# A change to a kernel

A Trainium2 kernel in raw Bass. Each change is traced through the code before it is run; then its result is given, and at the end why.

## The inputs

From the reference program:

~~~python
D_MODEL = 1024
BATCH = 1
SEQ = 512
DEPTH = 1
EPS = 1e-6
D_FF = 2816
N_MOD = 9
GLA_HEADS = 4
GLA_DK = D_MODEL // 2
GLA_DV = D_MODEL
GLA_HK = GLA_DK // GLA_HEADS
GLA_HV = GLA_DV // GLA_HEADS
GLA_RANK = 16
GLA_TAU = 16.0
GLA_CHUNK = 64
FOX_HEADS = 16
FOX_HD = D_MODEL // FOX_HEADS
FOX_W = FOX_HEADS * FOX_HD
Q_BLOCK = 128
SPLITS = (GLA_DK, GLA_DK, GLA_DV, GLA_RANK, GLA_DV, FOX_W, FOX_W, FOX_W, FOX_HEADS, D_MODEL, D_MODEL)
IN_COLS = 2 * GLA_DK + 2 * GLA_DV + GLA_RANK + 3 * FOX_W + FOX_HEADS + 2 * D_MODEL
NSA_HEADS = 8
NSA_GROUPS = 2
NSA_HPG = NSA_HEADS // NSA_GROUPS
NSA_DH = 64
CMP_STRIDE = 16
CMP_LEN = 2 * CMP_STRIDE
CMP_HIDDEN = 128
SEL_BLOCK = 64
SEL_TOPK = 16
WINDOW = 512
NSA_QBLOCK = 64
FORCE_BONUS = 1e4
RET_HEADS = 8
RET_DK = 64
RET_DV = 64
RET_CHUNK = 128
ROPE_BASE = 10000.0
NEG = -1e30
NSA_QW = NSA_HEADS * NSA_DH
NSA_KVW = NSA_GROUPS * NSA_DH
RET_QW = RET_HEADS * RET_DK
RET_VW = RET_HEADS * RET_DV
IN_W = sum(IN_WIDTHS)
def setup_inputs(seed=0):
    out = dict(first_inputs(seed))
    for name, value in second_inputs(seed + 1).items():
        if name != "x":
            out[name + "_2"] = value
    return out
def setup_inputs(seed=0):
    import zlib
    import numpy as np
    out = dict(_drawn_inputs(seed))
    spreads = {}
    factors = {'g_post': 2.71,
     'b_a': 4.386,
     'b_f': 56.464,
     'g_gla': 4.439,
     'ada_b_2': 4.115,
     'norm1_w_2': 6.657,
     'norm2_w_2': 5.734,
     'cmp_k_pe_2': 25.947,
     'cmp_v_pe_2': 38.864,
     'ret_norm_w_2': 27.466,
     'norm3_w_2': 23.212,
     'final_norm_w_2': 8.629}
    for name, (base, spread) in spreads.items():
        noise = np.random.default_rng([zlib.crc32(name.encode()), seed]).standard_normal(out[name].shape)
        drawn = base * np.exp(spread * noise) if base else spread * noise
        out[name] = __import__('jax').numpy.asarray(drawn.astype(out[name].dtype))
    for name, factor in factors.items():
        out[name] = (out[name] * factor).astype(out[name].dtype)
    return out
~~~

## The kernel

This version passes the check below. Parts that the changes do not touch are left out, as marked.

~~~python
from contextlib import ExitStack
import numpy as np
import concourse.bass as bass
from concourse import mybir
ALU = mybir.AluOpType
ACT = mybir.ActivationFunctionType
AX = mybir.AxisListType
F32 = mybir.dt.float32
F32R = mybir.dt.float32r
BF16 = mybir.dt.bfloat16
P = 128
D = 1024
T = 512
# ... lines 14 to 22 left out
NC = T // 16 - 1
LEVELS = (128, 64, 32, 16, 8, 4, 2)
# ... lines 25 to 71 left out
        self.engine, self.sem, self.base, self.k, self.per, self.i = engine, sem, 0, 0, 0, 0
# ... lines 73 to 108 left out
    k, before = turn(c), c
# ... lines 110 to 112 left out
def build(nc, A, stages=STAGES, last=True):
    phases, n_slabs = plan(stages)
    ds = bass.ds
    with ExitStack() as ctx:
        def sem(name):
            return ctx.enter_context(nc.semaphore(name))
        cursor = [nc.sbuf_base + (-nc.sbuf_base) % 64]
        def sb(name, shape, dt=F32):
            size = int(np.prod(shape[1:])) * {BF16: 2}.get(dt, 4)
            if size >= 1024:
                cursor[0] += -cursor[0] % 512
            t = nc.alloc_sbuf_tensor_at(name, shape, dt, offset=cursor[0])
            cursor[0] += size + (-size) % 64
            assert cursor[0] <= nc.sbuf_usable_end, (name, cursor[0] - nc.sbuf_usable_end)
            return t
# ... lines 128 to 143 left out
        cursor[0] = h_at
# ... lines 145 to 158 left out
        ssacc_at = cursor[0]
        ssacc = sb("ssacc", [P, T])
        sq = sb("sq", [P, 2, T])
        rstd_at = cursor[0]
        rstd = sb("rstd", [P, T])
        end = cursor[0]
        fkl = []
        for z, at in enumerate((ssacc_at, rstd_at)):
            cursor[0] = at
            fkl.append(sb(f"fk_lo_{'ab'[z]}", [P, T], F32R))
        cursor[0] = end
# ... lines 170 to 172 left out
        cursor[0] = silu_at
# ... lines 174 to 187 left out
        cursor[0] = shared
# ... lines 189 to 191 left out
        cursor[0] = shared
# ... lines 193 to 198 left out
        cs = sb("cs", [P, T])
# ... lines 200 to 218 left out
        gla_at, cursor[0] = cursor[0], oal_at + (KT - HG) * T * 4
        lax = sb("lax", [P, HG, T])
        cursor[0] = gla_at
# ... lines 222 to 225 left out
        cursor[0] = ob_at
# ... lines 227 to 232 left out
        fneg = (fneg0, sq)
        pb = sb("pb", [P, 4, T])
        pt = sb("pt", [P, 2, TT, T])
        cursor[0] = wa2_at
# ... lines 237 to 241 left out
        cursor[0] = att_at
        mg = sb("mg", [P, KT, T])
        sga1 = sb("sga1", [P, T])
        mt = sb("mt", [P, 2, T])
        cursor[0] = shared
# ... lines 247 to 252 stand in the diff
        orl = sb("or_lo", [P, NP, T], F32R)
        gates_at = cursor[0]
# ... lines 255 to 257 left out
        cursor[0] = gates_at
        w1 = sb("w1", [P, 2, 16, P])
        cursor[0] = m2_at
        kss = [sb(f"ks_{z}", [P, T], F32R) for z in "ab"]
        kws = [sb(f"kw_{z}", [P, T], F32R) for z in "ab"]
        ksl = [sb(f"ks_lo_{z}", [P, T], F32R) for z in "ab"]
        kwl = [sb("kw_lo_a", [P, T], F32R), kwl_b]
# ... lines 265 to 271 stand in the diff
        cmask = sb("cmask", [P, TT, NC])
        cvalid = sb("cvalid", [P, TT])
        loop_at = cursor[0]
# ... lines 275 to 281 left out
        cursor[0] = loop_at
# ... lines 283 to 286 left out
        nnm = sb("nnm", [P, 16])
        nrs = sb("nrs", [P, 16])
        nri = sb("nri", [P, 16])
# ... lines 290 to 296 stand in the diff
        rqkh = sb("rqk_hi", [P, 2, T], F32R)
        rqkl = sb("rqk_lo", [P, 2, T], F32R)
# ... lines 299 to 305 stand in the diff
        rad = sb("rad", [P, 4, T])
# ... lines 307 to 312 stand in the diff
        cursor[0] = m2_at
        mh2 = sb("m2_hi", [P, KT, T], F32R)
        ml2 = sb("m2_lo", [P, KT, T], F32R)
# ... lines 316 to 319 left out
        ST, SC2, TP, OV = (ctx.enter_context(nc.psum_tensor(f"bank{b}", [P, T], F32)) for b in range(4, 8))
        SC = [SC0, SC1]
        TB = [TP, ST]
# ... lines 323 to 332 left out
        def halves(h):
            return slice(HALF * h, HALF * (h + 1))
        def head_at(a):
            return slice(64 * a, 64 * (a + 1))
        def scratch(n):
            return (SC0, OV)[n % 2][:, 0:HALF]
        def squared(t):
            return (SC0, OV)[t % 2][:]
# ... lines 341 to 375 left out
        f_qh, n_kh, n_qh, n_pv = sem("f_qh"), sem("n_kh"), sem("n_qh"), sem("n_pv")
        r_qkh, r_qkl = sem("r_qkh"), sem("r_qkl")
        p_sum, p_hi, p_lo = sem("p_sum"), sem("p_hi"), sem("p_lo")
# ... lines 379 to 389 stand in the diff
        def lin(c, n=0, i=0):
            return c + n * i if n else c
        def stage_of(kind, n):
            return STAGES.index((kind, n))
        heads = {}
        for _, _, m, _ in phases:
            heads[m], heads[m + 1] = SC2, TP
# ... lines 397 to 403 left out
        def _(sp):
            W = A["slabs"]
            def first_slabs(*cs):
                for c in cs:
# ... lines 408 to 427 left out
            for kind, first, _, _ in phases[1:] + [("end", n_slabs, 0, 0)]:
# ... lines 429 to 445 left out
                if kind == "mix1":
                    for dst, name in ((lmask, "lmask"), (segm, "segm")):
                        sp.dma_start(dst[:], A[name]).then_inc(m1_in, 16)
                if kind == "mix2":
                    for dst, name in ((w1, "w1"), (w2, "w2"), (cpe, "cpe"), (causal, "causal"), (cmask, "cmask"), (cvalid, "cvalid")):
                        sp.dma_start(dst[:], A[name]).then_inc(m2_in, 16)
# ... lines 452 to 460 left out
        def _(pool):
            def low(c, n=0, i=0):
                s = slot(c)
                pool.wait_ge(hi_done, lin(order(c, n) + 1, n, i))
                nc.gpsimd.tensor_tensor(wl[s][:], raw[s][:], wh[s][:], ALU.subtract).then_inc(lo_done, 1)
            def h_low(p, half):
                hc, done = halves(half), 16 * p + 8 * half
                for n in range(KT):
                    pool.wait_ge(hh_done, done + n + 1)
                    nc.gpsimd.tensor_tensor(hl[:, n, hc], xr[:, n, hc], hh[:, n, hc], ALU.subtract).then_inc(h_done, 1)
            pool.wait_ge(lo_done, AHEAD + len(ONCE))
            at = AHEAD + len(ONCE)
            for b, (_, first, _, _) in enumerate(phases[1:] + [("end", n_slabs, 0, 0)], 1):
# ... lines 474 to 491 left out
        def _(act):
            chain = Chain(act, act_chain)
            def high(c, n=0, i=0):
# ... lines 495 to 498 left out
                nc.scalar.activation(wh[s][:], raw[s][:], ACT.Copy).then_inc(hi_done, 1)
# ... lines 500 to 510 left out
            def root(dst, src):
                nc.scalar.activation(dst, src, ACT.Sqrt, scale=1.0 / D, bias=epsc[:, 0:1]).then_inc(std_done, 1)
            def std(b, half):
# ... lines 514 to 529 left out
            def out_tiles(b, c, m, per, late=()):
                nxt = c + KT * per
                table(ACT.Sqrt)
                for t in range(PLAIN[b]):
# ... lines 534 to 538 left out
                    if TWO[b]:
# ... lines 540 to 545 left out
                        nc.scalar.activation(squared(t) if t else ssacc[:], src, ACT.Square).then_inc(sq_done, 1)
                        if t < len(late):
                            ada_load(late[t])
                    else:
# ... lines 550 to 552 left out
                        nc.scalar.activation(sq[:, t % 2] if t else ssacc[:], x[:, t], ACT.Square).then_inc(sq_done, 1)
                if per > 1:
                    high(nxt)
            def out_halves(b, c, m, half):
                hc, t0, bk = halves(half), PLAIN[b], acc[(m + PLAIN[b] + half) % 2]
                if not TWO[b]:
# ... lines 559 to 561 left out
                    for t in range(t0, KT):
                        nc.scalar.activation(sq[:, t % 2, hc], x[:, t, hc], ACT.Square).then_inc(sqh_done, 1)
# ... lines 564 to 568 left out
                for t in range(t0, KT):
                    src = bk[:, halves(t - t0)]
                    act.wait_ge(ssadd, SSADD[b] + t - 1)
                    nc.scalar.activation(sq[:, t % 2, hc], src, ACT.Square).then_inc(sqh_done, 1)
# ... lines 573 to 635 left out
            def leave(dst, m, func=ACT.Copy, **kw):
                nc.scalar.activation(dst, bank(m)[:], func, **kw).then_inc(acc_free[m % 2], 1)
            def leave_turned(dst, m):
# ... lines 639 to 641 left out
                nc.scalar.activation(out[:, :, 1], src[:, :, 1, ::-1], ACT.Copy).then_inc(acc_free[m % 2], 1)
            def mix1(c, m, _):
                act.wait_ge(slab_done, c)
                step(c, ahead=False)
                nc.scalar.activation(nar[:], bank(m)[0:48, :], ACT.Copy).then_inc(acc_free[m % 2], 1)
# ... lines 647 to 649 left out
                def logits(h):
                    act.wait_ge(la_ready, h + 1)
                    b = COLS["b_a"] + h
                    nc.scalar.activation(lax[:, h], (SC0, SC1, OV, ST)[h][:], ACT.Identity, bias=cols[:, b:b + 1]).then_inc(la_x, 1)
# ... lines 654 to 722 left out
            def gla_exponentials(i, levels=range(len(LEVELS))):
# ... lines 724 to 731 left out
                for t in range(TT):
                    tile_cs = cs[:, P * t:P * (t + 1)]
                    ins = nc.scalar.activation(ek[:, P * t:P * (t + 1)], tile_cs[:, ::-1] if t % 2 else tile_cs, ACT.Exp, scale=-1.0,
                                               bias=cs[:, P * t + P - 1:P * t + P])
# ... lines 736 to 747 left out
            def gla_head(c, m, i, ahead, values=(0, 1)):
# ... lines 749 to 755 left out
                nc.scalar.activation(ac0[:], SC2[:], ACT.Copy).then_inc(g_cross_out, 1)
                act.wait_ge(g_cross, 2 * i + 2)
                nc.scalar.activation(ac1[:], ST[:, 0:2 * P], ACT.Copy).then_inc(g_cross_out, 1)
# ... lines 759 to 763 left out
                nc.scalar.activation(osq[:, 0], OV[:], ACT.Square).then_inc(g_osq, 1)
                nc.scalar.activation(osq[:, 1], TP[:], ACT.Square).then_inc(g_osq, 1)
# ... lines 766 to 778 left out
                for e in range(2):
                    act.wait_ge(g_gated, 2 * i + e + 1)
                    nc.scalar.activation(oah[:, ds(2 * i + e, 1)].rearrange("p a t -> p (a t)"), og[:, e], ACT.Copy)\
# ... lines 782 to 790 left out
            def fox_step(c, m, z, i, u):
                step(c + z, 4, i)
                if z == 0:
                    for a in range(2):
                        ins = nc.scalar.activation(fqs[a][head_at(a), u], acc[m % 2][head_at(a)], ACT.Copy, scale=0.125)
                    ins.then_inc(f_qh, 1)
                elif z == 1:
                    for a in range(2):
                        nc.scalar.activation(fks[a][head_at(a), u], acc[(m + 1) % 2][head_at(a)], ACT.Copy)
                    for a in range(2):
                        ins = nc.scalar.activation(fks[a][head_at(1 - a), u], acc[(m + 1) % 2][head_at(a)], ACT.Copy)
# ... lines 802 to 807 left out
            def fox_pair(c, m, i, u, slabs):
# ... lines 809 to 813 left out
                def turned(j):
                    a, t = j % 2, j // 2
                    act.wait_ge(f_t, 8 * i + j + 1)
                    nc.scalar.activation(pt[:, a, 0:t + 1, P * t:P * (t + 1)],
                                         TB[a][:, 0:P * (t + 1)].rearrange("p (k q) -> p k q", q=P), ACT.Copy).then_inc(f_te, 1)
# ... lines 819 to 840 left out
                nc.scalar.activation(obh[:, ds(i, 1)].rearrange("p a t -> p (a t)"), OV[:], ACT.Copy).then_inc(f_hi, 1)
            def mix2(c, m, _):
                for u, dst in enumerate((craw[:, 0], craw[:, 1], kss, vst[:, 0], kws, vst[:, 1])):
                    step(c + u, ahead=u > 0)
                    if u in (2, 4):
                        for a in range(2):
                            ins = nc.scalar.activation(dst[a][head_at(a)], acc[(m + u) % 2][head_at(a)], ACT.Copy)
                        ins.then_inc(n_kh, 1)
                    else:
                        leave(dst, m + u)
                    if u in (3, 5):
                        act.wait_ge(n_kh, (u - 1) // 2)
                        for a in range(2):
                            keys = (kss, kws)[u // 4][a]
                            nc.scalar.activation(keys[head_at(1 - a)], keys[head_at(a)], ACT.Copy)
                step(c + 6)
                nc.scalar.activation(gt24[:], acc[(m + 6) % 2][0:24, :], ACT.Sigmoid).then_inc(acc_free[(m + 6) % 2], 1)
                for kv in range(2):
                    act.wait_ge(n_hid, kv + 1)
                    nc.scalar.activation(chid[:, kv, :, 0:NC], (SC0, SC2)[kv][:, 0:2 * NC].rearrange("p (g n) -> p g n", g=2), ACT.Silu)\
                        .then_inc(n_act, 1)
                act.wait_ge(n_cw, 1)
# ... lines 863 to 869 stand in the diff
                nsa_query(m)
                with act.Fori(0, NP - 1) as i:
                    nsa_pair(c, m, i, 4)
                nsa_pair(c, m, NP - 1, 3)
# ... lines 874 to 880 stand in the diff
                    ret_step(c, m, z, 0)
                ret_rounded(0)
                ret_step(c, m, 3, 0)
# ... lines 884 to 894 left out
                for j in range(KT):
# ... lines 896 to 899 left out
                    nc.scalar.activation(mh2[:, j], mt2[:, j % 2], ACT.Copy).then_inc(q_hi, 1)
# ... lines 901 to 904 left out
            def nsa_query(m):
                nc.scalar.activation(nq[:], acc[m % 2][:], ACT.Copy, scale=0.125).then_inc(n_qh, 1)
                for a in range(2):
                    ins = nc.scalar.activation(nqs[a][head_at(a)], acc[m % 2][head_at(a)], ACT.Copy, scale=0.125)
                ins.then_inc(n_qh, 1)
            def nsa_pair(c, m, i, slabs):
# ... lines 911 to 915 left out
                def turned(j):
# ... lines 917 to 920 left out
                    nc.scalar.activation(npt[:, j % 2, 0:t + 1, P * t:P * (t + 1)],
                                         TB[j % 2][:, 0:P * (t + 1)].rearrange("p (k q) -> p k q", q=P), ACT.Copy).then_inc(n_te, 1)
                act.wait_ge(n_cd, i + 1)
                nc.scalar.activation(cb[:, :, 0:NC], cb[:, :, 0:NC], ACT.Exp).then_inc(n_ce, 1)
                for b in range(8 + 1):
# ... lines 926 to 931 left out
                        turned(2 * b - 2)
                    if b:
# ... lines 934 to 940 stand in the diff
                        leave(sga2[:, ds(2 * i + u, 1)].rearrange("p a t -> p (a t)"), m + 1 + u)
                    if b == (7 if slabs == 4 else 6):
# ... lines 943 to 950 left out
                nc.scalar.activation(onh[:, ds(i, 1)].rearrange("p a t -> p (a t)"), OV[:], ACT.Copy).then_inc(n_hi, 1)
            def decays(i):
                return A["rdec"][ds(2 * i, 2)].rearrange("a p t -> p a t")
            def ret_step(c, m, z, i):
# ... lines 955 to 958 left out
                elif z < 3:
                    act.wait_ge(r_qk, 2 * i)
                    src, scale = acc[(m + z) % 2], (1.0, 0.125)[z - 1]
                    nc.scalar.activation(rqr[:, z - 1], src[:], ACT.Copy, scale=scale)
                    for at in range(0, P, 32):
                        turn_at = at + (32 if at % 64 == 0 else -32)
                        ins = nc.scalar.activation(rtmp[at:at + 32, z - 1], src[turn_at:turn_at + 32], ACT.Copy,
# ... lines 966 to 969 left out
            def ret_rounded(i):
                for z in range(2):
                    act.wait_ge(r_qk, 2 * i + z + 1)
                    nc.scalar.activation(rqkh[:, z], rqk[:, z], ACT.Copy).then_inc(r_qkh, 1)
            def ret_high(i):
                act.wait_ge(r_g, i + 1)
                nc.scalar.activation(orh[:, ds(i, 1)].rearrange("p a t -> p (a t)"), rout[:], ACT.Copy).then_inc(r_hi, 1)
            def ret_pair(c, m, i, last_pair, behind):
# ... lines 978 to 983 left out
                among(0)
                if not last_pair:
# ... lines 986 to 991 stand in the diff
                nc.scalar.activation(ro[:], OV[:], ACT.Copy).then_inc(r_ro, 1)
                among(1)
                act.wait_ge(r_var, i + 1)
                nc.scalar.activation(rstd[:], TP[:], ACT.Sqrt, bias=epsc[:, 0:1]).then_inc(r_std, 1)
# ... lines 996 to 1005 left out
            for n in range(0, KT, 2):
                act.wait_ge(x_in[n // 2], 16)
                nc.scalar.activation(y[:, n], x[:, n], ACT.Square).then_inc(sx_done, 1)
            act.wait_ge(x_std, 1)
            nc.scalar.activation(silu_c[:, 0, 0:T], SC0, ACT.Copy)
            nc.scalar.activation(silu_c[:, 0, T:D], OV[:], ACT.Copy).then_inc(silu_c_done, 1)
# ... lines 1012 to 1016 left out
            nc.scalar.activation(rstd[:], SC1, ACT.Copy).then_inc(x_std, 1)
            high(1)
            for n in range(KT):
# ... lines 1020 to 1025 left out
                nc.scalar.activation((SC0, OV)[n % 2][:], xr[:, n], ACT.Identity, bias=bias, scale=scale).then_inc(u_done, 2)
# ... lines 1027 to 1036 left out
        def _(dve):
# ... lines 1038 to 1060 left out
            def norm_h(p, half, ev, rows):
# ... lines 1062 to 1067 left out
                for pair in range(0, KT, 2):
# ... lines 1069 to 1072 left out
                    for n in (pair, pair + 1):
                        dve.wait_ge(hh_done, done + n + 1)
                        V.scalar_tensor_tensor(hl[:, n, hc], scratch(n), mod[:, b, 24 * v + n:24 * v + n + 1], hh[:, n, hc],
                                               ALU.add, ALU.subtract).then_inc(h_done, 1)
# ... lines 1077 to 1129 left out
            def out_tiles(b, c, m, per, pieces=()):
# ... lines 1131 to 1134 left out
                for t in range(PLAIN[b]):
# ... lines 1136 to 1155 left out
                    if t:
# ... lines 1157 to 1159 left out
                        V.tensor_tensor(ssacc[:], ssacc[:], sq[:, t % 2], ALU.add).then_inc(ssadd, 1)
# ... lines 1161 to 1200 left out
            def ffn(c, m, f):
                def unit(c, m, n, i, j, pieces, b):
# ... lines 1203 to 1212 left out
                    V.tensor_tensor(act_l[:, ds(j, 1)].rearrange("p a t -> p (a t)"), prod[:],
                                    act_h[:, ds(j, 1)].rearrange("p a t -> p (a t)"), ALU.subtract).then_inc(prodlo, 1)
# ... lines 1215 to 1233 left out
            def mix1(c, m, _):
# ... lines 1235 to 1285 left out
                with dve.Fori(0, KT // 2) as i:
                    for u in range(2):
# ... lines 1288 to 1297 left out
                        V.tensor_tensor(flat(oal), mt[:, u], flat(oah), ALU.subtract).then_inc(p_lo, 1)
# ... lines 1299 to 1302 left out
            def gla_distances(i):
# ... lines 1304 to 1308 left out
                for l, b in enumerate(LEVELS):
# ... lines 1310 to 1315 left out
                    V.tensor_tensor(keys[:, :, :, h:], ref[:, :, n:][:, :, ::-1].to_broadcast([P, 2, n, h]),
                                    cv[:, :, n:, :h][:, :, ::-1, ::-1], ALU.subtract).then_inc(g_lev_diff, 1)
            def gla_head(c, m, i, ahead, then=()):
# ... lines 1319 to 1334 left out
                def values():
                    for e in range(2):
                        dve.wait_ge(g_vT, 2 * i + e + 1)
                        V.tensor_copy(vtok[:, :, P * e:P * (e + 1)], (TP, OV)[e][:].rearrange("p (k q) -> p k q", q=P)).then_inc(g_vtok, 1)
# ... lines 1339 to 1355 left out
                for w in range(2):
                    own = ident[:, ::-1] if w else ident[:]
                    ins = V.tensor_tensor(adiag[:].rearrange("p (u w) q -> p u w q", w=2)[:, :, w],
                                          SC0.rearrange("p (u w q) -> p u w q", w=2, q=P)[:, :, w],
                                          own.rearrange("p (o q) -> p o q", o=1).to_broadcast([P, 2, P]), ALU.mult)
# ... lines 1361 to 1387 left out
                for e in range(2):
                    ins = V.scalar_tensor_tensor(og[:, e], (OV, TP)[e][:], cols[:, gain + e:gain + e + 1], rstd[:], ALU.mult, ALU.mult)
# ... lines 1390 to 1396 left out
            def gla_low(i):
                dve.wait_ge(g_gated, 2 * i + 2)
                for e in range(2):
                    dve.wait_ge(g_hi, 2 * i + e + 1)
                    j = ds(2 * i + e, 1)
                    V.tensor_tensor(oal[:, j].rearrange("p a t -> p (a t)"), og[:, e],
                                    oah[:, j].rearrange("p a t -> p (a t)"), ALU.subtract).then_inc(g_lo, 1)
            def fox_low(m, z, i, u):
                dve.wait_ge(f_qh, 2 * i + z + 1)
                if z == 0:
                    for a in range(2):
                        ins = V.scalar_tensor_tensor(fqs[a][head_at(1 - a), u], acc[m % 2][head_at(a)], 0.125,
                                                     fqs[a][head_at(a), u], ALU.mult, ALU.subtract)
                    ins.then_inc(acc_free[m % 2], 1)
                else:
                    for a in range(2):
                        ins = V.tensor_tensor(fkl[a][head_at(a)], acc[(m + 1) % 2][head_at(a)], fks[a][head_at(a), u], ALU.subtract)
                    ins.then_inc(acc_free[(m + 1) % 2], 1)
            def fox_pair(m, i, u, ahead):
                dve.wait_ge(fneg_in, 16 * i + 16)
                dve.wait_ge(m1_in, 48)
                for t in range(TT):
# ... lines 1419 to 1437 left out
                    if t == 0:
                        dve.wait_ge(f_vT, i + 1)
                        V.tensor_copy(fvtok[:], SC2[:].rearrange("p (k q) -> p k q", q=P)).then_inc(f_vtok, 1)
# ... lines 1441 to 1444 left out
                V.tensor_tensor(obl[:, j].rearrange("p a t -> p (a t)"), OV[:], obh[:, j].rearrange("p a t -> p (a t)"),
                                ALU.subtract).then_inc(f_lo, 1)
            def mix2(c, m, _):
                dve.wait_ge(n_kh, 1)
                for a in range(2):
                    ins = V.tensor_tensor(ksl[a][head_at(a)], bank(m + 2)[head_at(a)], kss[a][head_at(a)], ALU.subtract)
# ... lines 1451 to 1457 stand in the diff
                for kv in range(2):
                    tile_evacuated(dve, m + kv)
# ... lines 1460 to 1466 left out
                for a in range(2):
                    ins = V.tensor_tensor(kwl[a][head_at(a)], acc[m % 2][head_at(a)], kws[a][head_at(a)], ALU.subtract)
                ins.then_inc(acc_free[m % 2], 1)
                for z, dst in enumerate((vstok, vwtok)):
                    dve.wait_ge(n_vT, z + 1)
                    V.tensor_copy(dst[:], SC[z][:].rearrange("p (k q) -> p k q", q=P)).then_inc(n_vtok, 1)
# ... lines 1473 to 1478 stand in the diff
                with dve.Fori(0, NP - 1) as i:
                    chain.enter(i, NSA_LINKS)
                    nsa_pair(c, m, i, True)
                chain.leave(NP - 1)
# ... lines 1483 to 1488 stand in the diff
                ret_low(0)
                ret_pair(c, m, 0, True, False)
# ... lines 1491 to 1504 left out
                def mixed_low(j):
                    dve.wait_ge(q_sum, j + 1)
                    dve.wait_ge(q_hi, j + 1)
                    V.tensor_tensor(ml2[:, j], mt2[:, j % 2], mh2[:, j], ALU.subtract).then_inc(q_lo, 1)
# ... lines 1509 to 1526 left out
            def nsa_low(m, i):
                dve.wait_ge(n_qh, 2 * i + 2)
                for a in range(2):
                    ins = V.scalar_tensor_tensor(nqs[a][head_at(1 - a)], acc[m % 2][head_at(a)], 0.125, nqs[a][head_at(a)],
                                                 ALU.mult, ALU.subtract)
                ins.then_inc(acc_free[m % 2], 1)
            def nsa_pair(c, m, i, ahead):
# ... lines 1534 to 1541 left out
                dve.wait_ge(n_cs, i + 1)
                dve.wait_ge(n_ct, i)
                for a in range(2):
                    ins = V.tensor_tensor(cb[:].rearrange("p (t a) j -> p t a j", a=2)[:, :, a, 0:NC],
                                          (SC2, TP)[a][:, 0:32 * TT].rearrange("p (t j) -> p t j", j=32)[:, :, 0:NC], cmask[:], ALU.add)
                chain.link(ins)
                chain.link(V.tensor_reduce(cm[:], valid, AX.X, ALU.max))
                V.tensor_tensor(valid, valid, per_score(cm[:]), ALU.subtract).then_inc(n_cd, 1)
                for b in range(8):
                    t = b % 4
                    w = P * (t + 1)
                    for a in range(2):
                        n = 2 * b + a
                        dve.wait_ge(n_s, 16 * i + n + 1)
                        if n >= 4:
                            dve.wait_ge(n_t, 16 * i + n - 3)
                        holds_waits(n)
# ... lines 1559 to 1564 stand in the diff
                        chain.link(V.reciprocal(nri[:, n:n + 1], nrs[:, n:n + 1]))
                        V.tensor_scalar(npb[:, n % 4, 0:w], npb[:, n % 4, 0:w], nri[:, n:n + 1],
                                        gcur[:, a, 1 + b // 4, t:t + 1], ALU.mult, ALU.mult).then_inc(n_p, 1)
                    if b == 0:
                        dve.wait_ge(n_ce, i + 1)
# ... lines 1570 to 1575 left out
                        V.tensor_tensor(valid, valid, per_score(csum[:]), ALU.mult).then_inc(n_cp, 1)
# ... lines 1577 to 1580 left out
                V.tensor_tensor(onl[:, j].rearrange("p a t -> p (a t)"), OV[:], onh[:, j].rearrange("p a t -> p (a t)"),
                                ALU.subtract).then_inc(n_lo, 1)
            def ret_values(i):
                dve.wait_ge(r_vT, i + 1)
                heads_of = SC2[:].rearrange("p (j d) -> p j d", d=64)
# ... lines 1586 to 1589 left out
            def ret_turned(z, m, i, per=0, at=0):
                tile_evacuated(dve, m + z + 1, per, at)
                V.tensor_tensor(rtmp[:, z], rtmp[:, z], rsin[:], ALU.mult)
                chain.link(V.tensor_tensor(rqk[:, z], rqr[:, z], rcos[:], ALU.mult))
                V.tensor_tensor(rqk[:, z], rqk[:, z], rtmp[:, z], ALU.add).then_inc(r_qk, 1)
            def ret_low(i):
                for z in range(2):
                    dve.wait_ge(r_qkh, 2 * i + z + 1)
                    V.tensor_tensor(rqkl[:, z], rqk[:, z], rqkh[:, z], ALU.subtract).then_inc(r_qkl, 1)
            def ret_gain(i):
                V.tensor_copy(rw[:], cols[:, ds(i + COLS["ret_norm"], 1)])
            def ret_inverse(i, parts):
                dve.wait_ge(r_std, i + 1)
# ... lines 1603 to 1606 left out
            def ret_out(m, i):
                chain.link(V.scalar_tensor_tensor(rout[:], ro[:], rw[:, 0:1], rstd[:], ALU.mult, ALU.mult))
                tile_evacuated(dve, m + 3, 4, i)
                V.tensor_tensor(rout[:], rout[:], rsg[:, ds(i, 1)].rearrange("p a t -> p (a t)"), ALU.mult).then_inc(r_g, 1)
                dve.wait_ge(r_g, i + 1)
                dve.wait_ge(r_hi, i + 1)
                j = ds(i, 1)
                V.tensor_tensor(orl[:, j].rearrange("p a t -> p (a t)"), rout[:], orh[:, j].rearrange("p a t -> p (a t)"),
                                ALU.subtract).then_inc(r_lo, 1)
            def ret_pair(c, m, i, ahead, behind):
# ... lines 1617 to 1619 left out
                for n in range(8):
# ... lines 1621 to 1623 left out
                        dve.wait_ge(r_pv, 8 * i + n - 3)
                    V.tensor_tensor(rad[:, n % 4, 0:w], SC[n % 2][:, 0:w], rdec[:, n % 2, 0:w], ALU.mult).then_inc(r_ad, 1)
                    if behind and n in (1, 3, 5):
# ... lines 1627 to 1632 stand in the diff
                    ret_turned(1, m + 4, i + 1, 4, i)
                    ret_low(i + 1)
            V.memset(ones[:, 0:1], 1.0)
# ... lines 1636 to 1648 left out
            def low(c):
                dve.wait_ge(hi_done, c + 1)
                V.tensor_tensor(wl[c][:], raw[c][:], wh[c][:], ALU.subtract).then_inc(lo_done, 1)
            def scaled_x(n):
                V.tensor_tensor(xr[:, n], x[:, n], rstd[:], ALU.mult).then_inc(xr_done, 1)
            def h_low(n):
                dve.wait_ge(u_done, 2 * n + 2)
                dve.wait_ge(hh_done, 2 * n + 2)
                V.tensor_tensor(hl[:, n], (SC0, OV)[n % 2][:], hh[:, n], ALU.subtract).then_inc(h_done, 2)
# ... lines 1658 to 1712 left out
        def _(pe):
# ... lines 1714 to 1717 left out
            def slab(c, out, xh, xl, n=0, i=0, tiles=range(KT), first=True, end=True, signal=slab_done, wait=True,
# ... lines 1719 to 1722 left out
                for j, k in enumerate(tiles):
# ... lines 1724 to 1728 left out
                    ins = MM(out, wl[s][:, k], a, start=False, stop=end and j == len(tiles) - 1)
# ... lines 1730 to 1733 left out
            def sum_plain(b, half):
                t0, at = HALF * half, sums_at(half)
                pe.wait_ge(ssadd, SSADD[b] + PLAIN[b])
                for t in range(2):
                    for q, a in enumerate((ssacc, yyacc, xyacc)):
                        MM(at[:, 3 * t + q:3 * t + q + 1], a[:, t0 + P * t:t0 + P * (t + 1)], ones[:, 0:1],
                           start=t == 0 and q == 0, stop=False, skip_group_check=True)
            def sum_split(b, half):
                t0, at = HALF * half, sums_at(half)
                pe.wait_ge(half_summed, 2 * (b - 1) + half + 1)
                for t in range(2):
                    tokens = slice(t0 + P * t, t0 + P * (t + 1))
                    for n in range(PLAIN[b], KT):
                        MM(at[:, 3 * t:3 * t + 2], sq[:, n % 2, tokens], one_s[:, n], start=False, stop=n == KT - 1,
                           skip_group_check=True)
                        ins = MM(at[:, 3 * t + 2:3 * t + 3], xr[:, n, tokens], ones[:, 0:1], start=False, stop=n == KT - 1,
                                 skip_group_check=True)
                ins.then_inc(s_sum, 1)
            def sum_out(b, half):
# ... lines 1753 to 1755 left out
                src = [ssacc] + [sq[:, (PLAIN[b] + z) % 2] for z in range(SPLIT[b])]
# ... lines 1757 to 1924 left out
            def gla_head(c, m, i):
# ... lines 1926 to 1952 left out
                for g in range(GROUPS - 1):
                    for _ in range(3 if i else 2):
                        next(filler)
                    own = range(2 * g, min(2 * g + 2, len(LEVELS)))
                    pe.wait_ge(g_lev_ready, len(LEVELS) * i + own[-1] + 1)
# ... lines 1958 to 1970 left out
                MM(SC2[:, 3 * P:4 * P], kp[:, 2 * P:3 * P], qp[:, 3 * P:4 * P], start=True, stop=True).then_inc(g_cross, 1)
# ... lines 1972 to 1977 left out
                for e in range(2):
# ... lines 1979 to 1987 left out
                    MM(out[:, 3 * P:4 * P], v(3), adiag[:, 3], start=False, stop=True, skip_group_check=True).then_inc(g_o, 1)
# ... lines 1989 to 2001 left out
            def fox_pair(c, m, i, u, slabs, fills=FOX_FILL, beyond=()):
# ... lines 2003 to 2016 left out
                for t in range(TT + 1):
# ... lines 2018 to 2028 left out
                    else:
                        tile_evacuated(pe, m + 2, 4, i)
                        for k in range(TT):
                            ins = nc.tensor.transpose(SC2[:, P * k:P * (k + 1)], fv[:, P * k:P * (k + 1)], ident[:])
# ... lines 2033 to 2037 left out
                for k in range(TT):
                    for a in range(2):
                        ins = MM(OV[64 * a:64 * (a + 1), P * k:T], fvtok[:, k, 64 * a:64 * (a + 1)], pt[:, a, k, P * k:T],
                                 start=k == 0, stop=k == TT - 1, skip_group_check=True)
# ... lines 2042 to 2046 left out
            def mix2(c, m, _):
# ... lines 2048 to 2052 left out
                for kv in range(2):
                    pe.wait_ge(n_pe, 4 * (kv + 1))
                    for l in range(16):
                        ins = MM((SC0, SC2)[kv][:, 0:2 * NC].rearrange("p (g n) -> p g n", g=2), w1[:, kv, l],
# ... lines 2057 to 2059 left out
                slab(c + 7, acc[(m + 7) % 2][:], *of(hh, hl), tiles=range(4), end=False, signal=None)
# ... lines 2061 to 2064 left out
                MM(OV[0:64, 0:64], chid[:, 1].rearrange("p g n -> p (g n)"), w2[:, 1], start=True, stop=True).then_inc(n_cw, 1)
# ... lines 2066 to 2072 left out
                for t in range(TT):
                    ins = nc.tensor.transpose(SC2[:, 24 * t:24 * (t + 1)], gt24[:, P * t:P * (t + 1)], ident[0:24, 0:24])
                ins.then_inc(n_vT, 1)
                c, m = c + 7, m + 7
                pe.wait_ge(n_kc, 2)
# ... lines 2078 to 2088 left out
                with pe.Fori(0, KT // 4) as i:
                    for u in range(4):
# ... lines 2091 to 2094 left out
                        slab(c + u, acc[(t + 1) % 2][:], *of(orh, orl, -NP), 4, i, range(NP, 2 * NP), wait=False,
                             fresh=(r_lo, -NP))
                c, m = c + KT, m + 2 * KT
                out_tiles(5, c, m, 1, mh2, ml2, (q_lo, 0))
            def nsa_pair(c, m, i, slabs, fills=NSA_FILL, beyond=()):
# ... lines 2100 to 2103 left out
                def half(a):
                    return slice(64 * a, 64 * (a + 1))
# ... lines 2106 to 2113 left out
                def values(br):
                    pe.wait_ge(n_te, 16 * i + 8 * br + 8)
                    for k in range(TT):
                        for a in range(2):
                            ins = MM(OV[half(a), P * k:T], (vstok, vwtok)[br][:, k, half(a)], npt[:, a, k, P * k:T],
                                     start=False, stop=br == 1 and k == TT - 1, skip_group_check=True)
                    ins.then_inc((n_pv, n_o)[br], 1)
                for b in range(8 + 1):
                    fill(fills[b])
                    if b == 0:
                        pe.wait_ge(n_vtok, 3)
                        pe.wait_ge(n_qh, 2 * i + 1)
                        for t in range(TT):
                            for a in range(2):
                                ins = MM((SC2, TP)[a][:, 32 * t:32 * t + NC], nq[half(a), P * t:P * (t + 1)], kct[half(a), 0:NC], start=True, stop=True)
                        ins.then_inc(n_cs, 1)
# ... lines 2130 to 2142 left out
                    if b == 2:
                        pe.wait_ge(n_cp, i + 1)
# ... lines 2145 to 2147 left out
                    if b == 2:
                        for t in range(TT):
                            ins = nc.tensor.transpose(SC2[0:64, P * t:P * (t + 1)], cb[:, 2 * t:2 * t + 2].rearrange("p a j -> p (a j)"),
# ... lines 2151 to 2159 stand in the diff
            def ret_values(m, i, per=0, at=0):
                tile_evacuated(pe, m, per, at)
                for t in range(TT):
                    ins = nc.tensor.transpose(SC2[:, P * t:P * (t + 1)], rvt[:, P * t:P * (t + 1)], ident[:])
                ins.then_inc(r_vT, 1)
            def ret_pair(c, m, i, slabs):
# ... lines 2166 to 2173 left out
                for s in range(TT + 1):
# ... lines 2175 to 2177 left out
                    if s < TT:
                        for z, (k, q) in enumerate(((rqkh, rqkh), (rqkh, rqkl), (rqkl, rqkh))):
                            for a in range(2):
                                h = slice(64 * a, 64 * (a + 1))
# ... lines 2182 to 2184 left out
                    if s >= 1:
                        j = s - 1
                        for a in range(2):
                            h = slice(64 * a, 64 * (a + 1))
                            MM(OV[h, P * j:T], rvtok[:, j, h], rad[:, (2 * j + a) % 4, 0:T - P * j], start=j == 0, stop=j == TT - 1,
# ... lines 2190 to 2197 stand in the diff
            pe.wait_ge(ready, 1)
            def keep_on(n):
                for _ in range(n):
                    MM(TP[:, 0:P], ones[:], ones[:], start=True, stop=True)
# ... lines 2202 to 2204 left out
            for j in range(KT):
                ins = MM((SC0, OV)[j // 4][:, P * (j % 4):P * (j % 4 + 1)], c_cols[:, j:j + 1].to_broadcast([P, P]), ident[:],
# ... lines 2207 to 2209 left out
            for z, n in enumerate((3, 5, 7)):
                pe.wait_ge(x_sum, z + 1)
                for t in range(TT):
                    ins = MM(ST[:, t:t + 1], y[:, n, P * t:P * (t + 1)], ones[:, 0:1], start=z == 0 and t == 0, stop=z == 2,
                             skip_group_check=True)
# ... lines 2215 to 2241 left out
    both = np.stack([gu[:FT], gu[FT:]], 1).reshape(-1, P, KT, P)
# ... lines 2243 to 2278 left out
def _constants():
# ... lines 2280 to 2290 left out
    end = (np.arange(NC) * 16 + 31)[None, None, :]
    c["cmask"] = np.where(end <= t, 0, NEG).astype(f)
# ... lines 2293 to 2295 left out
    c["rcos"], c["rsin"] = np.cos(ang).astype(f), np.sin(ang).astype(f)
    c["rblk"] = np.kron(np.eye(2), np.full((64, 64), 1 / 64)).astype(f)
# ... lines 2298 to 2343 left out
~~~

## The check

Each version is built for the chip and then run in the instruction-level simulator with its race detector on. The run must end, and the outputs must be finite and agree with the reference within bounds. A version can fail by a data race, a semaphore race, a deadlock, NaN or inf, wrong values, a read of memory that it has not written, or a refusal by the build. The simulator fills memory that was never written with NaN and refuses most reads of bytes that still belong to an earlier tile. The race detector takes semaphore waits and drains, with what follows from them, as order. Queue order serves between TensorE's matmuls and transposes, except in the row-tile case below; on another engine it does not order a compute instruction's write after an earlier compute instruction's read, whatever the distance. It also counts as data races, when nothing orders them, two engines on one PSUM bank and 32-partition quadrant, reads included; two matmuls from different row tiles of one tiling mode into one bank and quadrant; and two Pool instructions in which different Q7 cores both read or both write the same 16 partitions, the cores being counted from each operand's start partition. A wait on an engine's compute instruction covers its earlier compute instructions. Most reads of SBUF or PSUM bytes last written under another tensor's name are refused, padding included.

## Change 1, to the kernel above

~~~diff
--- before.py
+++ after.py
@@ -247,6 +247,12 @@
         end, cursor[0] = cursor[0], ssacc_at
         kwl_b = sb("kw_lo_b", [P, T], F32R)
         cursor[0] = end
+        end, cursor[0] = cursor[0], rstd_at
+        ctl = sb("ct_lo", [P, T], F32R)
+        cursor[0] = end
+        end, cursor[0] = cursor[0], ssacc_at
+        rsql = sb("rsq_lo", [P, T], F32R)
+        cursor[0] = end
         onh = sb("on_hi", [P, NP, T], F32R)
         onl = sb("on_lo", [P, NP, T], F32R)
         orh = sb("or_hi", [P, NP, T], F32R)
@@ -265,7 +271,7 @@
         vstok = sb("vstok", [P, TT, P])
         vwtok = sb("vwtok", [P, TT, P])
         kct = sb("kct", [P, 32])
-        vctok = sb("vctok", [64, P])
+        vcs = sb("vc_s", [P, P], F32R)
         gtok = sb("gtok", [P, TT, 24])
         gcur = sb("gcur", [P, 2, 3, TT])
         causal = sb("causal", [P, T])
@@ -290,7 +296,7 @@
         cb = sb("cb", [P, 2 * TT, 32])
         cm = sb("cm", [P, 2 * TT])
         csum = sb("csum", [P, 2 * TT])
-        ct = sb("ct", [64, T])
+        cth = sb("ct_hi", [P, T], F32R)
         cursor[0] = m2_at
         rqr = sb("rqr", [P, 2, T])
         rqk = sb("rqk", [P, 2, T])
@@ -299,7 +305,8 @@
         rtmp = sb("rtmp", [P, 2, T])
         rcos = sb("rcos", [P, T])
         rsin = sb("rsin", [P, T])
-        rblk = sb("rblk", [P, P])
+        rblk0 = sb("rblk0", [P, P])
+        rblk = sb("rblk", [P, P], F32R)
         rvt = sb("rvt", [P, T])
         rvtok = sb("rvtok", [P, TT, P])
         rdec = sb("rdec", [P, 2, T])
@@ -307,6 +314,7 @@
         rsg = sb("rsg", [P, NP, T])
         ro = sb("ro", [P, T])
         rsq = sb("rsq", [P, T])
+        rsqh = sb("rsq_hi", [P, T], F32R)
         rout = sb("rout", [P, T])
         rw = sb("rw", [P, 1])
         rmean = sb("rmean", [P, 2 * TT])
@@ -379,11 +387,11 @@
         f_gate, q_gate = sem("f_gate"), sem("q_gate")
         m2_in, n_pe, n_hid, n_act = sem("m2_in"), sem("n_pe"), sem("n_hid"), sem("n_act")
         n_cw, n_kc, n_vT, n_vtok = sem("n_cw"), sem("n_kc"), sem("n_vT"), sem("n_vtok")
-        n_cs, n_cd, n_ce, n_cp, n_ct, n_cte = (sem(f"n_{z}") for z in ("cs", "cd", "ce", "cp", "ct", "cte"))
+        n_cs, n_cd, n_ce, n_cp, n_ct, n_cte, n_ctl = (sem(f"n_{z}") for z in ("cs", "cd", "ce", "cp", "ct", "cte", "ctl"))
         n_s, n_sm, n_e, n_p, n_t, n_te, n_o, n_hi, n_lo = (sem(f"n_{z}") for z in ("s", "sm", "e", "p", "t", "te", "o", "hi", "lo"))
         r_in, r_dec, r_qk, r_vT, r_vtok = (sem(f"r_{z}") for z in ("in", "dec", "qk", "vT", "vtok"))
         r_s, r_ad, r_pv, r_ro = (sem(f"r_{z}") for z in ("s", "ad", "pv", "ro"))
-        r_sq, r_var, r_std, r_g, r_hi, r_lo = (sem(f"r_{z}") for z in ("sq", "var", "std", "g", "hi", "lo"))
+        r_sq, r_sql, r_var, r_std, r_g, r_hi, r_lo = (sem(f"r_{z}") for z in ("sq", "sql", "var", "std", "g", "hi", "lo"))
         q_half = sem("q_half")
         q_sum, q_hi, q_lo = sem("q_sum"), sem("q_hi"), sem("q_lo")
         out_sent = [sem("out_sent0"), sem("out_sent1")]
@@ -863,7 +871,7 @@
                 nc.scalar.activation(kct[:, 0:NC], ST[:, 0:NC], ACT.Copy).then_inc(n_kc, 1)
                 act.wait_ge(n_cw, 2)
                 for g in range(2):
-                    ins = nc.scalar.activation(vctok[32 * g:32 * g + 32, 64 * g:64 * (g + 1)], OV[32 * g:32 * g + 32, 0:64], ACT.Copy)
+                    ins = nc.scalar.activation(vcs[32 * g:32 * g + 32, 64 * g:64 * (g + 1)], OV[32 * g:32 * g + 32, 0:64], ACT.Copy)
                 ins.then_inc(n_kc, 1)
                 c, m = c + 7, m + 7
                 step(c)
@@ -874,7 +882,7 @@
                 c, m = c + 4 * NP, m + 4 * NP
                 act.wait_ge(n_lo, NP)
                 ret_step(c, m, 0, 0)
-                for dst, name in ((rcos, "rcos"), (rsin, "rsin"), (rblk, "rblk")):
+                for dst, name in ((rcos, "rcos"), (rsin, "rsin"), (rblk0, "rblk")):
                     act.dma_start(dst[:], A[name]).then_inc(r_in, 16)
                 act.dma_start(rdec[:], decays(0)).then_inc(r_dec, 16)
                 for z in range(1, 3):
@@ -934,7 +942,8 @@
                         turned(2 * b - 1)
                     if b == 2:
                         act.wait_ge(n_ct, i + 1)
-                        nc.scalar.activation(ct[:], SC2[0:64, :], ACT.Copy).then_inc(n_cte, 1)
+                        nc.scalar.activation(cth[0:64], SC2[0:64, :], ACT.Copy).then_inc(n_cte, 1)
+                        nc.scalar.activation(cth[64:128], SC2[0:64, :], ACT.Copy).then_inc(n_cte, 1)
                     if b in (2, 4):
                         u = b // 4
                         step(c + 1 + u, 4, i)
@@ -986,6 +995,7 @@
                     act.wait_ge(r_ad, 8 * i + 8)
                     act.dma_start(rdec[:], decays(i + 1)).then_inc(r_dec, 16)
                 act.wait_ge(r_pv, 8 * i + 8)
+                nc.scalar.activation(rsqh[:], OV[:], ACT.Square)
                 nc.scalar.activation(rsq[:], OV[:], ACT.Square).then_inc(r_sq, 1)
                 if behind:
                     ret_high(i - 1)
@@ -1451,7 +1461,8 @@
                 ins.then_inc(acc_free[m % 2], 1)
                 dve.wait_ge(m2_in, 96)
                 V.memset(chid[:], 0.0)
-                V.memset(vctok[:], 0.0)
+                V.memset(vcs.bitcast(F32)[:], 0.0)
+                V.memset(ctl.bitcast(F32)[64:128], 0.0)
                 for a in range(2):
                     V.memset(ksl[a].bitcast(F32)[head_at(1 - a)], 0.0)
                     V.memset(kwl[a].bitcast(F32)[head_at(1 - a)], 0.0)
@@ -1473,6 +1484,10 @@
                 dve.wait_ge(n_vT, 3)
                 V.tensor_copy(gtok[:], SC2[:, 0:24 * TT].rearrange("p (t j) -> p t j", j=24)).then_inc(n_vtok, 1)
                 dve.wait_ge(n_vtok, 3)
+                dve.wait_ge(n_kc, 2)
+                for g in range(2):
+                    own, cut = slice(32 * g, 32 * g + 32), slice(64 * g, 64 * (g + 1))
+                    V.tensor_tensor(vcs[64 + 32 * g:96 + 32 * g, cut], OV[own, 0:64], vcs[own, cut], ALU.subtract)
                 chain.link(V.memset(cb[:], 0.0))
                 c, m = c + 7, m + 7
                 nsa_low(m, 0)
@@ -1483,6 +1498,7 @@
                 nsa_pair(c, m, NP - 1, False)
                 c, m = c + 4 * NP, m + 4 * NP
                 dve.wait_ge(r_in, 48)
+                V.tensor_copy(rblk[:], rblk0[:])
                 ret_values(0)
                 ret_turned(0, m, 0)
                 ret_turned(1, m, 0)
@@ -1559,6 +1575,9 @@
                         V.tensor_tensor_reduce(out=npb[:, n % 4, 0:w], in0=SC[a][:, 0:w], in1=causal[:, T - w:T],
                                                scale=-1.0, scalar=3e38, op0=ALU.add, op1=ALU.min,
                                                accum_out=nnm[:, n:n + 1]).then_inc(n_sm, 1)
+                    if b == 3:
+                        dve.wait_ge(n_cte, 2 * i + 1)
+                        V.tensor_tensor(ctl[0:64], SC2[0:64, :], cth[0:64], ALU.subtract).then_inc(n_ctl, 1)
                     for a in range(2):
                         n = 2 * b + a
                         dve.wait_ge(n_e, 16 * i + n + 1)
@@ -1627,6 +1646,8 @@
                         ret_inverse(i - 1, {1: (0, 1), 3: (2,), 5: (3,)}[n])
                 if behind:
                     ret_out(m, i - 1)
+                dve.wait_ge(r_sq, i + 1)
+                V.tensor_tensor(rsql[:], rsq[:], rsqh[:], ALU.subtract).then_inc(r_sql, 1)
                 if ahead:
                     ret_values(i + 1)
                     ret_turned(0, m + 4, i + 1, 4, i)
@@ -2151,9 +2172,12 @@
                                                       ident[:])
                         ins.then_inc(n_ct, 1)
                     if b == 3:
-                        pe.wait_ge(n_cte, i + 1)
+                        pe.wait_ge(n_cte, 2 * i + 2)
                         pe.wait_ge(n_lo, i)
-                        MM(OV[:], vctok[:], ct[:], start=True, stop=False, skip_group_check=True)
+                        MM(OV[:], vcs[:], cth[:], start=True, stop=False, skip_group_check=True)
+                    if b == 4:
+                        pe.wait_ge(n_ctl, i + 1)
+                        MM(OV[:], vcs[:], ctl[:], start=False, stop=False, skip_group_check=True)
                 fill(fills[9])
                 values(1)
                 fill(KT)
@@ -2190,8 +2214,9 @@
                                skip_group_check=True).then_inc(r_pv, 1)
                 fill(3)
                 pe.wait_ge(r_in, 48)
-                pe.wait_ge(r_sq, i + 1)
-                MM(TP[:], rblk[:], rsq[:], start=True, stop=True).then_inc(r_var, 1)
+                pe.wait_ge(r_sql, i + 1)
+                MM(TP[:], rblk[:], rsqh[:], start=True, stop=False)
+                MM(TP[:], rblk[:], rsql[:], start=False, stop=True).then_inc(r_var, 1)
                 if slabs == 4:
                     ret_values(m + 4, i + 1, 4, i)
                 fill(8 * slabs)
~~~

### Trace

1. The hunks in order.
   - `ctl` is placed at `rstd_at` and `rsql` at `ssacc_at`, both [P,T] F32R, with the cursor restored.
   - `vctok` [64,P] becomes `vcs` [P,P] F32R.
   - `ct` [64,T] becomes `cth` [P,T] F32R.
   - `rblk0` and `rsqh` are new, and `rblk` becomes F32R.
   - Semaphores `n_ctl` and `r_sql` are new.
   - ACT writes the `vcs` diagonal and loads `rblk0`. It writes `cth` twice out of SC2, each with an `n_cte` increment. It writes `rsqh` before `rsq`.
   - DVE zeroes `vcs` and `ctl[64:128]`, writes the low rows of `vcs`, copies `rblk`, and writes `ctl[0:64]` and `rsql`.
   - PE waits `n_cte` at 2i+2, multiplies `cth` at b=3 and `ctl` at b=4, and splits the variance matmul in two.

2. Space. `vcs` has a row of 128*4 = 512 bytes, as `vctok` had, and `cth` has 2048 as `ct` had. `ctl` and `rsql` reuse old places. Only `rblk0` (512) and `rsqh` (2048) grow the retention area. Its total cannot be formed because the neighbouring declarations are left out.

3. Are the compressed values complete? ACT writes rows 0-31, columns 0-63 and rows 32-63, columns 64-127. DVE writes rows 64-95 and 96-127 with the same column cuts. The remaining bytes come from the memset of all 128 rows. With `cth` holding the high part in both halves, the product is vhi*chi + vlo*chi. With `ctl` holding the low part above zeros it adds vhi*clo. The arithmetic is complete.

4. Is the low part of `vcs` ordered? `dve.wait_ge(n_kc, 2)` follows both ACT writes and their OV reads, so the OV read and the subtraction are safe. PE reads `vcs` at b=3 after `n_cte`. That follows `n_ct`, which follows `n_cp` from DVE, and `n_cp` covers DVE's earlier instructions. This closes. ACT reaches `n_kc` = 2 on `n_cw` = 2 without anything that DVE does after its wait, as far as the printed lines show.

5. Does `ctl` survive as zeros? The memset names `ctl` through a bitcast, in the form used for `ksl`. `rstd` is next printed as written in `ret_pair`, after `r_var`. Between them the NSA pairs write only `ctl[0:64]`. The rows 64-127 read by the b=4 matmul are therefore last written under the name `ctl`. The users of `rstd` before `mix2` are left out in part, but the third slab, behind `n_kh`, comes after h was formed.

6. The two ACT evacuations. For i=0, ACT waits `n_ct` >= 1. It reads `SC2[0:64]` into `cth[0:64]` and moves `n_cte` to 1, then reads `SC2[0:64]` again into `cth[64:128]` and moves it to 2. PE waits for 2, so its matmul sees both halves. For i=1 the values are 3 and 4. For the last pair, i = NP-1, they are 2NP-1 and 2NP. The counts agree, and there is a single incrementing engine.

7. The DVE reader of the same bank. At b=3 the lines are `dve.wait_ge(n_cte, 2 * i + 1)` and `V.tensor_tensor(ctl[0:64], SC2[0:64, :], cth[0:64], ALU.subtract)`. For i=0 the wait passes at `n_cte` = 1, when only the first ACT copy is known to be done. The second copy reads `SC2[0:64, :]`, quadrants 0 and 1 of that bank, and DVE reads the same quadrants. The SBUF bytes are safe: DVE reads `cth[0:64]` while ACT writes `cth[64:128]`. PSUM is different. The Trainium skill's page "PSUM — Partial Sum Buffer" states that a ScalarE read with a VectorE read in one bank and quadrant raises the collision, and that the readers may get wrong data.

8. Does an earlier DVE wait imply the second copy? Before this point DVE has passed `n_s` for n = 6 and 7, and `n_t` up to 16i+4.
   - The `n_t` values belong to transposes of b=0 and b=1 probabilities, four behind. The ACT work they can need is `turned` work or exponentials of b <= 2, printed before the `cth` copies.
   - The `n_e` waits of DVE's b=2 trip are met by exponentials that ACT issues before the copies. DVE's own b=3 `n_e` waits come after the subtraction.
   - The b=3 `n_s` scores are issued by PE. Its printed wait on `n_cte` 2i+2 stands after the score section of that trip. The waits inside the score section are left out, but its operands and the banks SC0 and SC1 have no tie to the second `cth` copy.

9. Could PE's slab filling give that order through `acc_free`? ACT's `leave(sga2...)` at b=2 comes after both copies and frees the bank of m+1. Only slab m+3 would need that release. The query bank m is released by DVE in `nsa_low`, so a fill for m+2 does not need it. The fill counts are left out, but a slab m+3 begun before the b=3 scores would have to outrun ACT's release of m+2 at b=4. No printed order closes the pair.

10. Does a semaphore value hide the overlap? The second ACT copy is issued directly after the first, with no wait between. DVE may be released in the same stretch. Whether or not they overlap in time, no wait orders these two reads, for i=0, the middle pairs and the last.

11. The PE side of the same accumulator. At b=4 `pe.wait_ge(n_ctl, i + 1)` is met by DVE in b=3, and that needs `n_cte`, which depends only on `n_ct` and `n_cp` of the same pair. No cycle arises. `start=False` adds to the columns that the b=3 matmul has written over the full width of OV.

12. Retention. `rsqh` and then `rsq` are written by ACT, and `r_sq` on the second covers the first. DVE waits `r_sq`, then writes `rsql`. PE waits `r_sql`, which also covers the earlier `rblk` copy made after `r_in` 48. The next pair's ACT writes come after ACT's `r_var` wait, so PE and DVE have finished with `rsqh` and `rsq`. The next `rsql` write follows that `r_sq`. `rsql` replaces `kw_lo_b`, whose PE reads ended with the NSA pairs. Both matmul operands are F32R. These close.

13. Forecast. Values, counts and zero rows hold up. The first weak point in time is the b=3 subtraction of the first NSA pair: DVE reads SC2 quadrants 0 and 1 behind `n_cte` 2i+1, while ACT's second copy of those quadrants signals only 2i+2. The check counts two engines on one bank and quadrant as a data race, reads included. A possible space overflow in the retention area is a lesser doubt, resting on left-out lines.

Verdict before the run: it fails with a data race (chance of passing: 7 in 100).

### Result

The version failed with a data race.

~~~text
PsumBankConflict: PSUM bank conflict (core 0): DVE READ(bank5) and the earlier Activation READ(bank5) both use PSUM bank 5, partitions 0-31, and nothing orders them: the earlier instruction is Activation instruction #1125 and engine DVE is only synchronized with Activation instructions through #1124.
Prior Instruction I-3003 : ACT Activation out=[dt.float32r@ct_hi_186_set+32768:[[512, 64], [1, 512]]] in=[dt.float32@bank5_set:[[512, 64], [1, 512]], 0, 1, 0] func=ActivationFunctionType.Copy  update:S[n_cte]++1
Current Instruction I-6197 : DVE TensorTensor wait:S[n_cte]>=R[DVE_tmp_6194] out=[dt.float32r@ct_lo_143_set:[[512, 64], [1, 512]]] in=[dt.float32@bank5_set:[[512, 64], [1, 512]], dt.float32r@ct_hi_186_set:[[512, 64], [1, 512]]] op=AluOpType.subtract  update:S[n_ctl]++1
~~~

## Trying a fix

Step 7 found it. Activation instruction #1125 is I-3003, the second `cth` copy out of bank5, `SC2`; DVE's I-6197 waits `n_cte` 2i+1 and so knows ACT only through #1124, the first copy. The DVE wait has to count both, 2i+2.

~~~diff
--- before.py
+++ after.py
@@ -1577,5 +1577,5 @@
                                                accum_out=nnm[:, n:n + 1]).then_inc(n_sm, 1)
                     if b == 3:
-                        dve.wait_ge(n_cte, 2 * i + 1)
+                        dve.wait_ge(n_cte, 2 * i + 2)
                         V.tensor_tensor(ctl[0:64], SC2[0:64, :], cth[0:64], ALU.subtract).then_inc(n_ctl, 1)
                     for a in range(2):
~~~

Each pair raises `n_cte` by two, so 2i+2 puts both ACT reads of `SC2` before the DVE read. The second copy follows the first with no wait between, and needs nothing of the DVE subtraction, so no cycle should arise. PE already waits for the same count. The build reached the race check, which eases the doubt over space. What remains is a later fault in retention or a wrong value that this race hid. Chance of passing: 87 in 100.

The patched version passed the check.

The pass confirms that the higher count orders the two reads of `SC2`, and that no second failure stood behind the race in this check; the patched version was not run on a chip. The patch cures the fault. It gives up only the overlap of DVE's subtraction with ACT's second copy, and keeps the whole change.

## Why change 1 failed

The check's own text gives the deciding rule: two engines on one PSUM bank and 32-partition quadrant race, reads included. Before the change the count could not go wrong here, since ACT made one copy of `SC2` into `ct` and DVE had no read of those transposes.

A chip could be harmed: the Trainium skill's page "PSUM — Partial Sum Buffer" reports that a ScalarE read and a VectorE read of one bank and quadrant, overlapping in time, raise `PSUM_COLLISION` and mostly return wrong data. Whether the two overlap in this kernel is not shown.

The trace in hindsight. The forecast was right, and step 7 decided it. Step 8 calls the exponentials "printed before the `cth` copies", but ACT's exponentials for the b trips stand in left-out lines, so their place was assumed, as were the waits in the score section. Step 9 is weak: it says slab m+3 "would have to outrun ACT's release of m+2 at b=4". Slab m+3 uses the bank of m+1, which ACT frees at b=2, so m+2's release is no obstacle. That step rested on the left-out fill counts; the message settles that no order reached the second copy. Step 11 says that `n_cte` "depends only on `n_ct` and `n_cp`", which is too narrow: ACT's copies also stand behind its `turned` work of b=2, and DVE's subtraction behind its b=3 waits on `n_s` and `n_t`; that no cycle arises is borne out by the pass. Step 5's claim about earlier users of `rstd` rested partly on left-out lines. The space doubt of step 13 is settled: the failing version built and ran, and the patched version keeps the same layout.

To carry over. When one PSUM evacuation is split into two reads with an increment each, any access by a second engine to the same bank and a shared quadrant must be ordered against both reads, even if it needs only the first read's SBUF output. For an access that comes after them, a wait that counts the last increment gives that order.
